# A change to a kernel

A Trainium2 kernel in raw Bass. Each change is traced through the code before it is run; then its result is given, and at the end why.

## The inputs

From the reference program:

~~~python
D_MODEL = 1024
BATCH = 1
SEQ = 1024
DEPTH = 2
N_META = 16
CHUNK = 64
META_PAD = CHUNK - N_META
D_MIX = D_MODEL
LRU_WIDTH = D_MIX // 2
LRU_HEADS = 8
LRU_HEAD_DIM = LRU_WIDTH // LRU_HEADS
LRU_C = 8.0
CONV_WIDTH = 4
CONV_LEFT = 2
CONV_RIGHT = CONV_WIDTH - 1 - CONV_LEFT
GLA_WIDTH = D_MIX - LRU_WIDTH
GLA_HEADS = 4
GLA_DV = GLA_WIDTH // GLA_HEADS
GLA_DK = GLA_DV // 2
GLA_RANK = 16
GLA_GATE_NORM = 16.0
D_FF = 4 * D_MODEL
EPS = 1e-6
IN_WIDTHS = [LRU_WIDTH, LRU_WIDTH,
             GLA_HEADS * GLA_DK, GLA_HEADS * GLA_DK,
             GLA_WIDTH, GLA_WIDTH,
             GLA_RANK, GLA_RANK]
D_IN = int(sum(IN_WIDTHS))
IN_SPLITS = [int(s) for s in np.cumsum(IN_WIDTHS)[:-1]]
kernel_name = "bidir_hymba_rglru_gla_block"
_drawn_inputs = setup_inputs
def setup_inputs(seed: int = 0) -> dict:
    key = jax.random.key(seed)
    ks = iter(jax.random.split(key, 40))
    nrm = lambda shape, scale: jax.random.normal(next(ks), shape, jnp.float32) * scale
    gain = lambda shape: 1.0 + nrm(shape, 0.05)
    def lam(shape):
        u = jax.random.uniform(next(ks), shape, jnp.float32, 0.9, 0.999)
        s = u ** (1.0 / LRU_C)
        return jnp.log(s) - jnp.log1p(-s)
    L = DEPTH
    return {
        "x": nrm((BATCH, SEQ, D_MODEL), 1.0),
        "meta_tokens": nrm((N_META, D_MODEL), 1.0),
        "norm_mix_pre": gain((L, D_MODEL)),
        "norm_mix_post": gain((L, D_MODEL)),
        "norm_mlp_pre": gain((L, D_MODEL)),
        "norm_mlp_post": gain((L, D_MODEL)),
        "w_in": nrm((L, D_MODEL, D_IN), D_MODEL ** -0.5),
        "conv_w": nrm((L, CONV_WIDTH, LRU_WIDTH), CONV_WIDTH ** -0.5),
        "conv_b": nrm((L, LRU_WIDTH), 0.01),
        "lru_wa_f": nrm((L, LRU_HEADS, LRU_HEAD_DIM, LRU_HEAD_DIM), LRU_HEAD_DIM ** -0.5),
        "lru_ba_f": nrm((L, LRU_WIDTH), 0.01),
        "lru_wx_f": nrm((L, LRU_HEADS, LRU_HEAD_DIM, LRU_HEAD_DIM), LRU_HEAD_DIM ** -0.5),
        "lru_bx_f": nrm((L, LRU_WIDTH), 0.01),
        "lru_lambda_f": lam((L, LRU_WIDTH)),
        "lru_wa_b": nrm((L, LRU_HEADS, LRU_HEAD_DIM, LRU_HEAD_DIM), LRU_HEAD_DIM ** -0.5),
        "lru_ba_b": nrm((L, LRU_WIDTH), 0.01),
        "lru_wx_b": nrm((L, LRU_HEADS, LRU_HEAD_DIM, LRU_HEAD_DIM), LRU_HEAD_DIM ** -0.5),
        "lru_bx_b": nrm((L, LRU_WIDTH), 0.01),
        "lru_lambda_b": lam((L, LRU_WIDTH)),
        "gla_wg_f": nrm((L, GLA_RANK, GLA_HEADS * GLA_DK), GLA_RANK ** -0.5),
        "gla_bg_f": nrm((L, GLA_HEADS * GLA_DK), 0.1),
        "gla_wg_b": nrm((L, GLA_RANK, GLA_HEADS * GLA_DK), GLA_RANK ** -0.5),
        "gla_bg_b": nrm((L, GLA_HEADS * GLA_DK), 0.1),
        "gla_head_norm": gain((L, GLA_WIDTH)),
        "w_out": nrm((L, D_MIX, D_MODEL), D_MIX ** -0.5),
        "w_mlp_up": nrm((L, D_MODEL, D_FF), D_MODEL ** -0.5),
        "w_mlp_down": nrm((L, D_FF, D_MODEL), D_FF ** -0.5),
    }
def setup_inputs(seed=0):
    import zlib
    import numpy as np
    out = dict(_drawn_inputs(seed))
    spreads = {}
    factors = {'lru_ba_f': 51.006,
     'lru_bx_f': 34.426,
     'lru_ba_b': 47.313,
     'lru_bx_b': 31.446,
     'gla_bg_f': 3.101,
     'gla_bg_b': 3.131}
    for name, (base, spread) in spreads.items():
        noise = np.random.default_rng([zlib.crc32(name.encode()), seed]).standard_normal(out[name].shape)
        drawn = base * np.exp(spread * noise) if base else spread * noise
        out[name] = __import__('jax').numpy.asarray(drawn.astype(out[name].dtype))
    for name, factor in factors.items():
        out[name] = (out[name] * factor).astype(out[name].dtype)
    return out
~~~

## The kernel

This version passes the check below. Parts that the changes do not touch are left out, as marked.

~~~python
import concourse.bass as bass
from concourse import mybir
from contextlib import ExitStack
L = 2
D = 1024
N_META, SEQ = 16, 1024
NT = N_META + SEQ
NB, BN = 3, 348
NP = NB * BN
KT = D // 128
LW, LT = 512, 4
DK, DV, HEADS, RANK = 64, 128, 4, 16
C, NC = 104, NT // 104
MID = C // 2 - 1
F_TILES, GROUPS, GT = 32, 8, 4
# ... lines 16 to 22 left out
 P_GOUT, P_ONE, P_SP, P_NSP, NPAR) = (0, 16, 20, 24, 28, 32, 36, 44, 48, 56, 64, 72, 80, 88, 96, 104, 112)
N_LOADED = P_SP
def j_x(t): return 6 * t + (t > 0)
def j_gate(t): return 6 * t + 1 + (t > 0)
def j_lru(t, n): return 6 * t + 3 + n
J_ZG, J_Q0, J_Q1, J_W, J_K, J_V, J_SG, J_O, J_MLP = 2, 25, 26, 27, 31, 33, 37, 41, 49
NJ = J_MLP + 12 * GROUPS
# ... lines 30 to 32 left out
PRE_MIX, POST_MIX, PRE_MLP, POST_MLP, NEXT_PRE_MIX = range(5)
# ... lines 34 to 37 left out
FIRST = 3
# ... lines 39 to 43 left out
def width(b):
    return min(BN, NT - b * BN)
def used(b):
    return slice(b * BN, b * BN + width(b))
def piece(n):
    return n % QT * 2, n // QT
def trunk_kernel(nc, x_in, w_units, w_zg, w_gates, w_decay, params, h_out):
    f32, f32r, bf16, u8 = mybir.dt.float32, mybir.dt.float32r, mybir.dt.bfloat16, mybir.dt.uint8
    ALU, ACT = mybir.AluOpType, mybir.ActivationFunctionType
    h_mid = nc.dram_tensor("h_mid", (L, KT, 128, NP), f32, kind="Internal").ap()
    ctx = ExitStack()
    with ctx:
        def sb(name, shape, dt=f32):
            return ctx.enter_context(nc.sbuf_tensor(name, shape, dt))
        def sem(name):
            return ctx.enter_context(nc.semaphore(name))
        X = sb("X", [128, KT, 2, NP], f32r)
        w_raw = sb("w_raw", [128, 2, 8, 128])
        w_hl = sb("w_hl", [128, 2, 2, 8, 128], f32r)
# ... lines 63 to 69 stand in the diff
        reset = sb("reset", [128, NT + 1], bf16)
        later = sb("later", [C, HEADS, C], u8)
        eps = sb("eps", [128, 1])
        b_mid = sb("b_mid", [128, 4, NC])
        b_tot = sb("b_tot", [128, 4, NC])
        fac = sb("fac", [128, 4, NC])
        TB = NP * 4
        base = (nc.sbuf_base + 31) // 32 * 32
        def at(name, shape, tile, dt=f32, extra=0):
            return nc.alloc_sbuf_tensor_at(name, shape, dt, offset=base + tile * TB + extra, align_bytes=16)
        A_RS, A_ACC, A_T, A_YL, A_T3, A_SG, A_D, A_QK = 0, 1, 2, 5, 9, 10, 14, 18
        rs = at("rs", [128, NP], A_RS)
        acc = at("acc", [128, NP], A_ACC)
        T = [at("T0", [128, NP], A_T), at("T1", [128, NP], A_T + 1), at("T2", [128, NP], A_T + 2), at("T3", [128, NP], A_T3)]
        y_lru = at("y_lru", [128, LT, NP], A_YL)
        lr = at("lr", [128, 2, NP], A_SG)
        li = at("li", [128, 2, NP], A_SG + 2)
# ... lines 87 to 92 stand in the diff
        hh = [T[0], at("hh1", [128, NP], A_QK + 7)]
        dd = at("dd", [128, 4, NP], A_D)
        vT = at("vT", [128, HEADS, NP], A_D)
        qi = at("qi", [128, 4, NP], A_QK)
        ki = at("ki", [128, 4, NP], A_QK + 4)
        sg = at("sg", [128, HEADS, NP], A_D)
        q1, k1 = at("q1", [128, NP], A_SG), at("k1", [128, NP], A_SG + 1)
        ee = at("ee", [128, 2, NP], A_SG + 2)
        v_tok = at("v_tok", [128, NC, HEADS * DV], A_T3)
        st_b = at("st_b", [128, NC, 2, DV], A_T)
        keys_t = at("keys_t", [128, 2, 2, 128], A_ACC)
        key_vals = at("key_vals", [128, 2, DV], A_ACC, extra=2048)
# ... lines 105 to 113 left out
        act_hi = at("act_hi", [128, GT, NP], A_YL, f32r)
        act_lo = at("act_lo", [128, GT, NP], A_SG, f32r)
        assert 4 * 2 * HEADS * C <= TB and 4 * NC * HEADS * DV <= 5 * TB and 4 * (NC + 2) * 2 * DV <= 3 * TB
        wslots = (w_hl[:, 0], w_hl[:, 1], w_third)
        banks = ctx.enter_context(nc.psum_tensor("banks", [128, 8, 512], f32))
        def ps(j, rows=128):
            s = (j % 2) * NB
            return banks[0:rows, s:s + NB, 0:BN]
        def blk(ap):
            return ap.rearrange("p (b n) -> p b n", b=NB)
        def cols(b):
            return slice(b * BN, (b + 1) * BN)
        def sum_bank(norm, b):
            return banks[:, 6 + (norm * NB + b) % 2, 0:BN]
        w_loaded = [sem(f"w_loaded{i}") for i in range(2)]
# ... lines 129 to 135 stand in the diff
        x_loaded = [sem(f"x_loaded{n}") for n in range(2 * NB)]
        mm_done = sem("mm_done")
        ps_free = [sem("ps_free_a"), sem("ps_free_b")]
        x_hi, x_lo = sem("x_hi"), sem("x_lo")
        sq_pair = sem("sq_pair")
        sq_h, sq_read = sem("sq_h"), sem("sq_read")
        sum_done, sum_read = sem("sum_done"), sem("sum_read")
# ... lines 143 to 148 stand in the diff
        softplus_step = sem("softplus_step")
        decay_step, d_ready = sem("decay_step"), sem("d_ready")
        fac_step, fac_in, fac_ready = sem("fac_step"), sem("fac_in"), sem("fac_ready")
        e_ready, qk_made = sem("e_ready"), sem("qk_made")
        silu_done = sem("silu_done")
        g_vt, g_ktb, g_kvb = sem("g_vt"), sem("g_ktb"), sem("g_kvb")
        vtok_ready, ktb_ready, stb_sum, stb_ready = sem("vtok_ready"), sem("ktb_ready"), sem("stb_sum"), sem("stb_ready")
        g_ktf, g_kvf, g_s, g_o, g_ss = (sem(n) for n in ("g_ktf", "g_kvf", "g_s", "g_o", "g_ss"))
        ktf_ready, p_fwd, p_ready = sem("ktf_ready"), sem("p_fwd"), sem("p_ready")
        stf_sum, stf_ready = sem("stf_sum"), sem("stf_ready")
        osq_ready, o_gated, ss_log, ors_ready, oy_ready = (sem(n) for n in ("osq_ready", "o_gated", "ss_log", "ors_ready", "oy_ready"))
        sq_y, acc_done = sem("sq_y"), sem("acc_done")
        hold_loaded = [sem(f"hold_loaded{i}") for i in range(3)]
        last_block, y_last = sem("last_block"), sem("y_last")
        y_scaled, y_new = sem("y_scaled"), sem("y_new")
        h_stored = sem("h_stored")
        act_sq, a_hi, a_lo = sem("act_sq"), sem("a_hi"), sem("a_lo")
        waited_pool, waited_dve = sem("waited_pool"), sem("waited_dve")
# ... lines 167 to 170 left out
        def done(l, j):
            return l * NJ + j + 1
# ... lines 173 to 176 left out
        def _(sp):
            sp.sem_inc(w_ready, 2)
            for s in (mm_done, *ps_free, ylru_done, lru_h, a_lo):
                sp.sem_inc(s, FIRST)
            sp.dma_start(par[:, :, 0:N_LOADED], params).then_inc(par_loaded, 16)
            sp.sem_inc(sum_read, 2)
            def pair(l, i):
                for s in range(2):
                    sp.wait_ge(w_ready, (l * PAIRS + i) * 2 + s + 1)
                    sp.dma_start(w_raw[:, s], w_units[l, i * 2 + s]).then_inc(w_loaded[s], 16)
            with sp.Fori(0, L) as l:
# ... lines 188 to 199 stand in the diff
        def _(pool):
            nc.gpsimd.memset(ones[:, :], 1.0).then_inc(const_step, 1)
            nc.gpsimd.memset(ident[:, :], 0.0).then_inc(const_step, 1)
            nc.gpsimd.memset(reset[:, :], 1.0).then_inc(const_step, 1)
            nc.gpsimd.memset(eps[:, :], EPS).then_inc(const_step, 1)
            pool.wait_ge(const_step, 4)
            nc.gpsimd.memset(reset[:, 0:NT + 1:C], 0.0).then_inc(const_step, 1)
# ... lines 207 to 218 left out
            def split(l, i, s, gain, before, slot):
                unit = (l * PAIRS + i) * 2 + s
                pool.wait_ge(w_loaded[s], 16 * (l * PAIRS + i + 1))
                pool.sem_inc(waited_pool, 1)
                if gain is None:
                    pool.sem_inc(w_scaled, 1)
                else:
                    nc.gpsimd.tensor_tensor(w_raw[:, s], w_raw[:, s], gains(l, gain), ALU.mult).then_inc(w_scaled, 1)
                pool.wait_ge(w_scaled, 2 * unit + 1)
                pool.wait_ge(mm_done, FIRST + before)
                pool.sem_inc(waited_pool, 1)
                nc.gpsimd.tensor_tensor(slot[:, 0], w_raw[:, s], gains(l, P_ONE), ALU.mult).then_inc(w_scaled, 1)
                pool.wait_ge(w_scaled, 2 * unit + 2)
                nc.gpsimd.tensor_tensor(slot[:, 1], w_raw[:, s], slot[:, 0].bitcast(f32), ALU.subtract).then_inc(w_ready, 1)
            def split_pair(l, i, gain, before0, before1, slots=(0, 1)):
                for s, before in ((0, before0), (1, before1)):
                    split(l, i, s, gain, before, wslots[slots[s]])
            def split_lo(xbase):
                for n in range(NX):
                    m, b = piece(n)
                    pool.wait_ge(x_hi, xbase + n + 1)
                    nc.gpsimd.tensor_tensor(X[:, m:m + 2, 1, cols(b)], Y[:, m:m + 2, cols(b)],
                                            X[:, m:m + 2, 0, cols(b)].bitcast(f32), ALU.subtract).then_inc(x_lo, 1)
            def downs(l, g, before0, before1):
# ... lines 243 to 248 stand in the diff
                pool.wait_ge(zgw_loaded, 16 * (l + 1))
                pool.sem_inc(waited_pool, 1)
                nc.gpsimd.tensor_tensor(zg_hl[:, :, 0], zg_raw[:, :, :], gains(l, P_GMIX, 2 * RANK), ALU.mult).then_inc(zgw_step, 1)
                pool.wait_ge(zgw_step, 2 * l + 1)
                pool.sem_inc(waited_pool, 1)
                nc.gpsimd.tensor_tensor(zg_raw[:, :, :], zg_raw[:, :, :], gains(l, P_GMIX, 2 * RANK), ALU.mult).then_inc(zgw_step, 1)
# ... lines 255 to 262 stand in the diff
                    split_pair(l, 6 + i, P_GMIX, done(l, J_K + 2 * i), done(l, J_K + 2 * i + 1), (1, 0))
                with pool.Fori(0, 4) as i:
                    split_pair(l, U_OUT // 2 + i, P_GOUT, done(l, J_O - 2 + 2 * i), done(l, J_O - 1 + 2 * i), (1, 0))
                split_pair(l, U_MLP // 2, P_GMLP, done(l, J_O + 6), done(l, J_O + 5), (1, 2))
                split(l, U_MLP // 2 + 1, 0, P_GMLP, done(l, J_O + 7), wslots[0])
                split_lo(l * X_PER + NX + LT + NC)
                split(l, U_MLP // 2 + 1, 1, P_GMLP, done(l, j_up(0, 0)), wslots[1])
                downs(l, 0, done(l, j_up(0, 2)), done(l, j_up(0, 3)))
                with pool.Fori(1, GROUPS) as g:
                    i0 = U_MLP // 2 + 4 * g
                    split_pair(l, i0, P_GMLP, done(l, j_down(g - 1, 5)), done(l, j_down(g - 1, 7)))
                    split_pair(l, i0 + 1, P_GMLP, done(l, j_up(g, 0)), done(l, j_up(g, 1)))
                    downs(l, g, done(l, j_up(g, 2)), done(l, j_up(g, 3)))
        @block.tensor
        def _(pe):
            def product(out, w, xs, first, last):
                for n, (wp, xp) in enumerate(((w[0], xs[0]), (w[0], xs[1]), (w[1], xs[0]))):
                    for b in range(NB):
                        ins = nc.tensor.matmul(out[:, b, 0:width(b)], wp, xp[:, used(b)],
                                               start=first and n == 0, stop=last and n == 2)
                return ins
            def wslot(s, k):
                return wslots[s][:, 0, k, :], wslots[s][:, 1, k, :]
            def xtile(k):
                return X[:, k, 0, :], X[:, k, 1, :]
            def take_set(l, j):
                pe.wait_ge(ps_free[j % 2], FIRST + l * SET_JOBS[j % 2] + j // 2)
            def unit_job(l, unit, s, jp, jx):
                pe.wait_ge(w_ready, l * UNITS + unit + 3)
                pe.wait_ge(ps_free[jp % 2], FIRST + l * SET_JOBS[jp % 2] + jx)
                for k in range(KT):
                    ins = product(ps(jp), wslot(s, k), xtile(k), k == 0, k == KT - 1)
                ins.then_inc(mm_done, 1)
            def product_block(j, b, w, xs, first, last):
                for n, (wp, xp) in enumerate(((w[0], xs[0]), (w[0], xs[1]), (w[1], xs[0]))):
                    ins = nc.tensor.matmul(ps(j)[:, b, 0:width(b)], wp, xp[:, used(b)], start=first and n == 0, stop=last and n == 2)
                return ins
            def take_sum_bank(l, norm, b):
                pe.wait_ge(sum_read, l * SUMS + norm * NB + b + 1)
            def add_piece(l, norm, n, sbase):
# ... lines 303 to 306 left out
                nc.tensor.matmul(sum_bank(norm, b), ones[:, :], sq[:, n % SQ_RING, 0, :], start=first, stop=last)\
                    .then_inc(sum_done if last else sq_read, 1)
            def first_pair(l, norm, unit, j, s, xbase, sbase):
# ... lines 310 to 316 left out
                for n in range(NX):
# ... lines 318 to 331 left out
                    add_piece(l, norm, n, sbase)
                    pe.wait_ge(x_lo, xbase + n + 1)
                    for k in (m, m + 1):
                        first = lo_pass(0, b, k)
                    if n == NX - 1:
                        first.then_inc(mm_done, 1)
                    for k in lag:
                        lo_pass(1, b, k)
                for k in range(QT, KT):
                    hi_passes(1, NB - 1, k)
# ... lines 342 to 368 stand in the diff
                for m, ks in ((0, (0, 1, 2)), (1, (0, 1, 2)), (0, (3,)), (1, (3,))):
                    jp = j_down(0, 2 * i + m)
                    if ks[0] == 0:
                        pe.wait_ge(ps_free[jp % 2], FIRST + l * SET_JOBS[jp % 2] + 6 * g + jp // 2)
                    for k in ks:
                        if i == 0 and m == 0:
                            pe.wait_ge(a_hi, l * F_TILES + GT * g + k + 1)
                            pe.wait_ge(a_lo, FIRST + l * F_TILES + GT * g + k + 1)
                        ins = product(ps(jp), wslot(s, m * 4 + k), (act_hi[:, k, :], act_lo[:, k, :]),
                                      k == 0, k == GT - 1)
                    if ks[0] == 3:
                        ins.then_inc(mm_done, 1)
            def last_down_unit(l, g):
                pe.wait_ge(w_ready, (l + 1) * UNITS + 2)
                j = j_down(g, KT - 2)
                for m in range(2):
                    take_set(l, j + m)
                    if m == 0:
                        for k in range(GT):
# ... lines 388 to 394 stand in the diff
                def key_transposes(c, d, bank, signal):
                    for j in range(2):
                        ins = nc.tensor.transpose(banks[0:C, bank, j * 128:(j + 1) * 128],
                                                  ki[:, 2 * d + j, chunk(c)], ident[:, :])
                    ins.then_inc(signal, 1)
                def key_values(c, kt, bank, signal):
                    for h in range(HEADS):
# ... lines 402 to 405 left out
                def to_rows(n):
                    if n == 0:
                        for j in (J_V + 2, J_V + 3):
                            pe.wait_ge(ps_free[j % 2], FIRST + freed(l, j))
# ... lines 410 to 432 left out
                for h in range(HEADS):
# ... lines 434 to 436 left out
                    for k in range(KT):
                        ins = product(ps(j), wslot(1 - h % 2, k), xtile(k), k == 0, k == KT - 1)
                        if k == KT - 1:
                            ins.then_inc(mm_done, 1)
                        for work, n in after.get(h * KT + k + 1, ()):
                            work(n)
                for j in (J_SG + 2, J_SG + 3):
                    pe.wait_ge(ps_free[j % 2], FIRST + freed(l, j))
# ... lines 445 to 511 left out
                for s in range(2):
                    half(s, range(LT, KT)).then_inc(mm_done, 1)
            pe.wait_ge(const_ready, 1)
            with pe.Fori(0, L) as l:
# ... lines 516 to 524 left out
                ins.then_inc(mm_done, 1)
# ... lines 526 to 536 left out
                pe.wait_ge(ps_free[J_ZG % 2], FIRST + freed(l, J_ZG))
                for n in range(4):
                    take_set(l, J_W + n)
                    for b in range(NB):
                        ins = nc.tensor.matmul(ps(J_W + n)[:, b, 0:width(b)], decay_w[:, n * 128:(n + 1) * 128],
                                               acc[0:4 * RANK, used(b)], start=True, stop=True)
                    ins.then_inc(mm_done, 1)
                with pe.Fori(0, 3) as i:
                    unit_job(l, 10 + 2 * i, 1, J_K, J_K // 2 + i)
                    unit_job(l, 11 + 2 * i, 0, J_K + 1, (J_K + 1) // 2 + i)
                gla(l, xbase)
                with pe.Fori(1, 3) as i:
                    unit_job(l, U_OUT + 2 * i, 1, J_O, J_O // 2 + i)
                    unit_job(l, U_OUT + 2 * i + 1, 0, J_O + 1, (J_O + 1) // 2 + i)
# ... lines 551 to 558 stand in the diff
                for i in range(4):
                    down_unit(l, 0, i)
                with pe.Fori(1, GROUPS - 1) as g:
                    for i in range(GT):
                        unit_job(l, U_MLP + 8 * g + i, i % 2, J_MLP + i, (J_MLP + i) // 2 + 6 * g)
                    for i in range(4):
                        down_unit(l, g, i)
                g = GROUPS - 1
                for i in range(GT):
                    unit_job(l, U_MLP + 8 * g + i, i % 2, j_up(g, i), j_up(g, i) // 2)
# ... lines 569 to 575 stand in the diff
        def _(act):
            def log_mean(l, norm, b):
                act.wait_ge(sum_done, l * SUMS + norm * NB + b + 1)
                nc.scalar.activation(rs[:, cols(b)], sum_bank(norm, b), ACT.Ln, scale=1.0 / D, bias=eps[:, 0:1])\
                    .then_inc(sum_read, 1)
            def inv_root(l, norm, b):
                act.wait_ge(sum_read, l * SUMS + norm * NB + b + 3)
                nc.scalar.activation(rs[:, cols(b)], rs[:, cols(b)], ACT.Exp, scale=-0.5).then_inc(rs_ready, 1)
            def split_hi_and_square(n, read):
                m, b = piece(n)
                nc.scalar.activation(X[:, m:m + 2, 0, cols(b)], Y[:, m:m + 2, cols(b)], ACT.Copy).then_inc(x_hi, 1)
                if n >= SQ_RING:
                    act.wait_ge(sq_read, read + squares_read(n))
                nc.scalar.activation(sq[:, n % SQ_RING], Y[:, m:m + 2, cols(b)], ACT.Square).then_inc(sq_h, 1)
# ... lines 590 to 604 left out
            def square_out(l, m, j, phase):
                if m < KT - 1:
                    act.wait_ge(ps_free[j % 2], FIRST + l * SET_JOBS[j % 2] + j // 2 + 1)
                    if m >= 3:
                        act.wait_ge(acc_done, l * 18 + phase * 9 + m - 2)
                    out = acc if m == 0 else T[2 + m % 2]
                    nc.scalar.activation(out[:, :], Y[:, m, :], ACT.Square).then_inc(sq_y, 1)
                else:
                    for b in range(NB):
# ... lines 614 to 625 stand in the diff
                    m, b = piece(n)
                    act.wait_ge(y_new, (l * 2 + phase) * NX + n + 1)
                    split_hi_and_square(n, (l * 2 + phase + 1) * NB * (QT - 1))
                    if n == 0:
                        inv_root(l, norm, 1)
                        inv_root(l, norm, 2)
                    if n + 3 < NX:
# ... lines 633 to 643 stand in the diff
            for n in range(NX):
                if n % 2 == 0:
                    act.wait_ge(x_loaded[n // 2], 16)
                    tiles, c = slice(n % QT * 2, n % QT * 2 + 4), cols(n // QT)
                    act.dma_start(h_out[0, tiles, :, c].rearrange("k p n -> p k n"), Y[:, tiles, c]).then_inc(h_stored, 16)
                split_hi_and_square(n, 0)
                sums_between(0, PRE_MIX, n)
            act.wait_ge(par_ready, 1)
            with act.Fori(0, L) as l:
                xbase = l * X_PER + NX
                last_sum(l, PRE_MIX)
                with act.Fori(0, LT) as t:
                    for n, (out, bias) in enumerate(((lr[:, 0], P_BAF), (li[:, 0], P_BXF), (lr[:, 1], P_BAB), (li[:, 1], P_BXB))):
                        jp = 3 + n
                        act.wait_ge(mm_done, FIRST + l * NJ + 6 * t + jp + 1)
                        if n == 1:
                            act.wait_ge(lru_h, FIRST + (l * LT + t) * 2)
                        nc.scalar.activation(blk(out), ps(jp), ACT.Sigmoid, bias=par[:, l, bass.ds(bias + t, 1)])\
                            .then_inc(ps_free[jp % 2], 1)
                    for d in range(2):
                        act.wait_ge(ps_free[1], FIRST + l * SET_JOBS[1] + 3 * t + d + 2)
                        nc.scalar.activation(lt_[:, d, 0:NT], lr[:, d, 0:NT], ACT.Tanh,
                                             scale=par[:, l, bass.ds(P_SP + 4 * d + t, 1)]).then_inc(lru_tanh, 1)
                    for d in range(2):
                        nc.scalar.activation(la[:, d, 0:NT], lr[:, d, 0:NT], ACT.Exp,
                                             scale=par[:, l, bass.ds(P_NSP + 4 * d + t, 1)]).then_inc(lru_a, 1)
# ... lines 670 to 672 left out
                    act.wait_ge(ps_free[0], FIRST + l * SET_JOBS[0] + 3 * t + 2)
# ... lines 674 to 679 left out
                for n in range(4):
                    act.wait_ge(mm_done, FIRST + done(l, J_W + n))
# ... lines 682 to 703 left out
                for h in range(HEADS):
                    act.wait_ge(ps_free[(J_SG + h) % 2], FIRST + freed(l, J_SG + h))
                    nc.scalar.activation(sg[:, h, 0:NT], sg[:, h, 0:NT], ACT.Silu).then_inc(silu_done, 1)
                act.wait_ge(stb_ready, (l + 1) * (NC - 1))
                def lru_hi(t):
                    if t == 0:
                        act.wait_ge(mm_done, FIRST + done(l, J_SG + 3))
# ... lines 711 to 763 left out
                def hidden(g, i):
                    jp = J_MLP + i
                    act.wait_ge(ps_free[jp % 2], FIRST + l * SET_JOBS[jp % 2] + 6 * g + jp // 2 + 1)
                    if i >= 2:
                        act.wait_ge(a_lo, FIRST + l * F_TILES + g * GT + i - 1)
                    else:
                        act.wait_ge(a_lo, FIRST + l * F_TILES + g * GT)
                    nc.scalar.activation(T[2 + i % 2][:, :], T[i % 2][:, :], ACT.Square).then_inc(act_sq, 1)
                    act.wait_ge(act_sq, l * F_TILES + g * GT + i + 1)
                    nc.scalar.activation(act_hi[:, i, :], T[2 + i % 2][:, :], ACT.Copy).then_inc(a_hi, 1)
# ... lines 774 to 781 left out
                for m in range(KT):
                    if m < 2:
                        act.wait_ge(a_lo, FIRST + (l + 1) * F_TILES)
# ... lines 785 to 788 left out
        def _(dve):
# ... lines 790 to 794 left out
            def scaled_out(l, jp, jx, jd, out, rows=128, factor=None):
                dve.wait_ge(mm_done, FIRST + jd)
# ... lines 797 to 801 left out
                ins.then_inc(ps_free[jp % 2], 1)
            def add_square(l, phase, m, b=None):
                last = m == KT - 1
                c = cols(b) if last else slice(0, NP)
                dve.wait_ge(sq_y, l * 20 + phase * 10 + m + 1 + (b if last else 0))
                if m >= 2:
                    dve.wait_ge(acc_done, l * 18 + phase * 9 + m - 1)
                V.tensor_tensor(acc[:, c], acc[:, c], T[0][:, c] if last else T[2 + m % 2][:, :], ALU.add).then_inc(acc_done, 1)
            def projected(l, phase, j0, add):
                for m in range(KT):
                    j = j0 + m
                    for b in range(NB) if m == KT - 1 else (None,):
                        if b is None or b == NB - 1:
                            dve.wait_ge(mm_done, FIRST + done(l, j))
                        else:
                            dve.wait_ge(last_block, l * 4 + phase * 2 + b + 1)
# ... lines 818 to 822 left out
                        ins.then_inc(y_last if b is not None and b < NB - 1 else ps_free[j % 2], 1)
# ... lines 824 to 830 left out
            def update(l, phase, gain):
                total = (l * 2 + phase) * NX
                for n in range(NX):
                    m, b = piece(n)
                    y = Y[:, m:m + 2, cols(b)]
                    if m == 0:
                        dve.wait_ge(rs_ready, l * SUMS + (POST_MIX + 2 * phase) * NB + b + 1)
# ... lines 838 to 840 left out
                    dve.wait_ge(hold_loaded[n % 3], 16 * ((l * 2 + phase) * (NX // 3) + n // 3 + 1))
# ... lines 842 to 848 left out
            for b in (NB - 1, 2 * NB - 1):
                V.memset(banks[:, b, width(NB - 1):BN], 0.0).then_inc(banks_zeroed, 1)
            dve.wait_ge(banks_zeroed, 2)
            lam, sp, nsp = (par[:, :, c:c + 8] for c in (P_LAM, P_SP, P_NSP))
# ... lines 853 to 871 left out
            V.tensor_scalar(nsp, sp, -1.0, None, ALU.mult).then_inc(par_ready, 1)
            for n in range(NX):
                add_pair(0, n)
            with dve.Fori(0, L) as l:
                xbase = l * X_PER + NX
                def root_to_state(t):
                    for d in range(2):
                        n = (l * LT + t) * 2 + d
                        dve.wait_ge(lru_root, n + 1)
                        V.tensor_tensor(li[:, d, 0:NT], li[:, d, 0:NT], lt_[:, d, 0:NT], ALU.mult).then_inc(lru_u, 1)
                    dve.wait_ge(ylru_done, FIRST + l * LT + t)
                    for d in range(2):
# ... lines 884 to 888 left out
                        V.tensor_tensor_scan(h, a, u, 0.0, ALU.mult, ALU.add).then_inc(lru_h, 1)
                def lru_result(t):
                    dve.wait_ge(lru_h, FIRST + (l * LT + t) * 2 + 2)
# ... lines 892 to 894 left out
                    V.tensor_tensor(y_lru[:, t, 0:NT], hh[0][:, 0:NT], gg[:, t, 0:NT], ALU.mult).then_inc(ylru_done, 1)
                def branch_in(t, first=False):
                    jp = 0 if first else 1
                    scaled_out(l, jp, 0, l * NJ + 6 * t + jp + 1, blk(xb[:, 2:2 + NP]))
                    dve.wait_ge(ps_free[jp], FIRST + l * SET_JOBS[jp] + 3 * t + 1)
                    V.memset(xb[:, 2 + NT:2 + NP], 0.0).then_inc(branch_end, 1)
                    dve.wait_ge(branch_end, l * LT + t + 1)
                def conv(t):
                    base = (l * LT + t) * 3
                    def tap(n):
                        return par[:, l, bass.ds(P_CONVW + 4 * t + n, 1)]
                    V.tensor_scalar(xc[:, :], xb[:, 0:NP], tap(0), par[:, l, bass.ds(P_CONVB + t, 1)], ALU.mult, ALU.add)\
                        .then_inc(conv_step, 1)
                    for n in range(1, 4):
# ... lines 909 to 914 stand in the diff
                def input_and_decay(t):
                    dve.wait_ge(xc_ready, l * LT + t + 1)
                    for d in range(2):
                        dve.wait_ge(ps_free[0], FIRST + l * SET_JOBS[0] + 3 * t + 3 + d)
                        V.tensor_tensor(li[:, d, 0:NT], li[:, d, 0:NT], xc[:, 0:NT], ALU.mult).then_inc(lru_ix, 1)
                    for d in range(2):
                        n = (l * LT + t) * 2 + d
                        dve.wait_ge(lru_a2, n + 1)
                        dve.wait_ge(lru_tanh, n + 1)
                        V.scalar_tensor_tensor(out=lt_[:, d, 0:NT], in0=lr[:, d, 0:NT], scalar=1.0, in1=lt_[:, d, 0:NT],
                                               op0=ALU.add, op1=ALU.mult).then_inc(lru_v, 1)
                dve.wait_ge(h_stored, 16 * (2 * NX * l + H_FIRST))
                dve.wait_ge(rs_ready, l * SUMS + (PRE_MIX + 1) * NB)
                dve.wait_ge(mm_done, FIRST + done(l, j_x(0)))
                V.memset(xb[:, 0:2], 0.0).then_inc(pad_zeroed, 1)
                V.memset(xb[:, 2 + NP:4 + NP], 0.0).then_inc(pad_zeroed, 1)
                dve.wait_ge(pad_zeroed, 2 * l + 2)
                branch_in(0, True)
                conv(0)
                gate_in(0, True)
                scaled_out(l, J_ZG, 0, done(l, J_ZG), blk(acc[0:4 * RANK, :]), rows=4 * RANK)
                input_and_decay(0)
                with dve.Fori(1, LT) as t:
# ... lines 938 to 943 stand in the diff
                    lru_result(t - 1)
                    input_and_decay(t)
                scaled_out(l, J_Q0, 0, done(l, J_Q0), blk(T[1][:, :]), factor=DK ** -0.5)
                root_to_state(LT - 1)
                dve.wait_ge(lru_v, (l + 1) * LT * 2)
                scaled_out(l, J_Q1, 0, done(l, J_Q1), blk(q1[:, :]), factor=DK ** -0.5)
                lru_result(LT - 1)
                for n in range(4):
                    dve.wait_ge(softplus_step, l * 12 + n + 1)
                    V.tensor_scalar(blk(dd[:, n, :]), ps(J_W + n), par[:, l, P_BG + n:P_BG + n + 1], 0.0, ALU.add, ALU.min)\
                        .then_inc(ps_free[(J_W + n) % 2], 1)
                for n in range(4):
                    if n == 2:
                        dve.wait_ge(ylru_done, FIRST + (l + 1) * LT)
# ... lines 958 to 960 left out
                    dve.wait_ge(ps_free[(J_W + n) % 2], FIRST + freed(l, J_W + n))
                    V.tensor_tensor(d_n, d_n, log_term, ALU.subtract).then_inc(decay_step, 1)
                    dve.wait_ge(decay_step, l * 8 + 2 * n + 1)
                    if n < 2:
                        V.tensor_tensor_scan(log_term, reset[:, 0:NT], d_n, 0.0, ALU.mult, ALU.add).then_inc(decay_step, 1)
# ... lines 966 to 974 left out
                    V.tensor_tensor(d_n.rearrange("p (c t) -> p c t", t=C), by_chunk,
                                    b_mid[:, n, :].unsqueeze(2).to_broadcast([128, NC, C]), ALU.subtract).then_inc(d_ready, 1)
                scaled_out(l, J_K + 1, 0, done(l, J_K + 1), blk(k1[:, :]))
                V.tensor_tensor(fac[:, :, :], b_tot[:, :, :], b_mid[:, :, :], ALU.subtract).then_inc(fac_step, 1)
# ... lines 979 to 981 left out
                for e, j in enumerate((J_Q0, J_Q1, J_K, J_K + 1)):
                    plain = (T[1], q1, T[0], k1)[e]
                    dve.wait_ge(ps_free[j % 2], FIRST + freed(l, j))
                    for d in range(2):
                        dve.wait_ge(e_ready, l * 8 + 2 * e + d + 1)
                        out = (qi if e < 2 else ki)[:, 2 * d + e % 2, 0:NT]
                        V.tensor_tensor(out, plain[:, 0:NT], ee[:, d, 0:NT], ALU.mult).then_inc(qk_made, 1)
# ... lines 989 to 996 left out
                def state_backward(n):
# ... lines 998 to 1006 left out
                    V.tensor_tensor(st_b[:, c - 1, :, :], key_vals[:, :, :],
                                    fac[:, 2:4, c:c + 1].to_broadcast([128, 2, DV]), ALU.mult).then_inc(stb_ready, 1)
# ... lines 1009 to 1027 left out
                def select(c):
                    dve.wait_ge(g_s, l * NC + c + 1)
                    dve.wait_ge(p_fwd, l * NC + c + 1)
                    dve.sem_inc(waited_dve, 1)
                    V.copy_predicated(p_t[0:C, c % 2], later[:, :, :].rearrange("p (r j) c -> p r (j c)", r=2),
                                      banks[0:C, 2:4, 2 * C:4 * C]).then_inc(p_ready, 1)
                def finish(c):
                    dve.wait_ge(ors_ready, l * NC + c + 1)
                    dve.wait_ge(o_gated, l * NC + c + 1)
                    V.tensor_tensor(o_y[:, c % 2, :], o_y[:, c % 2, :], o_rs[:, c % 2, :], ALU.mult).then_inc(oy_ready, 1)
                    dve.wait_ge(x_hi, xbase + LT + c + 1)
                    dve.wait_ge(oy_ready, l * NC + c + 1)
                    cols = slice(c * C, (c + 1) * C)
# ... lines 1041 to 1046 left out
                for c in range(NC):
                    if c + 1 < NC:
                        select(c + 1)
                    if c < NC - 1:
# ... lines 1051 to 1059 left out
                        V.tensor_tensor(st_f[:, (c + 1) % 2], key_vals[:, :, :],
                                        fac[:, 0:2, c:c + 1].to_broadcast([128, 2, DV]), ALU.mult).then_inc(stf_ready, 1)
# ... lines 1062 to 1066 left out
                    V.tensor_tensor(heads(o_y[:, c % 2, :]),
                                    banks[:, 4:6, 0:2 * C].rearrange("p r (j c) -> p r j c", j=2),
                                    by_parity(sg[:, :, c * C:(c + 1) * C]), ALU.mult).then_inc(o_gated, 1)
# ... lines 1070 to 1077 left out
                def group(g, jd):
                    def relu(i):
                        jp = J_MLP + i
                        dve.wait_ge(mm_done, FIRST + jd + i + 1)
                        if i >= 2:
                            dve.wait_ge(act_sq, l * F_TILES + g * GT + i - 1)
                        V.scalar_tensor_tensor(out=blk(T[i % 2][:, :]), in0=ps(jp), scalar=0.0, in1=blk(rs[:, :]),
                                               op0=ALU.max, op1=ALU.mult).then_inc(ps_free[jp % 2], 1)
                    def hidden_lo(i):
                        dve.wait_ge(a_hi, l * F_TILES + g * GT + i + 1)
# ... lines 1088 to 1094 left out
                def down_sum(m, jd, first):
                    jp = J_MLP + GT + m
                    dve.wait_ge(mm_done, FIRST + jd + GT + m + 1)
# ... lines 1098 to 1101 left out
                    ins.then_inc(ps_free[jp % 2], 1)
                dve.wait_ge(rs_ready, l * SUMS + (PRE_MLP + 1) * NB)
# ... lines 1104 to 1114 left out
def kernel(**inputs):
# ... lines 1116 to 1126 left out
    w_gates = np.zeros((L, LT, 128, 4, 128), np.float32)
# ... lines 1128 to 1155 left out
        for at, name in ((P_CONVB, "conv_b"), (P_BAF, "lru_ba_f"), (P_BXF, "lru_bx_f"), (P_BAB, "lru_ba_b"),
                         (P_BXB, "lru_bx_b"), (P_LAM, "lru_lambda_f"), (P_LAM + 4, "lru_lambda_b"),
                         (P_BG, "gla_bg_f"), (P_BG + 2, "gla_bg_b"), (P_GMIX, "norm_mix_pre"),
                         (P_GMIXPOST, "norm_mix_post"), (P_GMLP, "norm_mlp_pre"), (P_GMLPPOST, "norm_mlp_post"),
                         (P_GOUT + 4, "gla_head_norm")):
# ... lines 1161 to 1171 left out
~~~

## The check

Each version is built for the chip and then run in the instruction-level simulator with its race detector on. The run must end, and the outputs must be finite and agree with the reference within bounds. A version can fail by a data race, a semaphore race, a deadlock, NaN or inf, wrong values, a read of memory that it has not written, or a refusal by the build. The simulator fills memory that was never written with NaN and refuses most reads of bytes that still belong to an earlier tile.

## Change 1, to the kernel above

~~~diff
--- before.py
+++ after.py
@@ -63,7 +63,7 @@
         par = sb("par", [128, L, NPAR])
         ones = sb("ones", [128, 128])
         ident = sb("ident", [128, 128])
-        gates_w = sb("gates_w", [128, 4, 128])
+        gates_raw = sb("gates_raw", [128, 4, 128])
         decay_w = sb("decay_w", [4 * RANK, 512])
         zg_raw = sb("zg_raw", [128, 8, 2 * RANK])
         zg_hl = sb("zg_hl", [128, 8, 2, 2 * RANK], f32r)
@@ -87,6 +87,8 @@
         la = at("la", [128, 2, NP], A_D)
         lt_ = at("lt", [128, 2, NP], A_D + 2)
         xc = at("xc", [128, NP], A_QK)
+        xc_hl = at("xc_hl", [128, 2, NP], A_T + 1, f32r)
+        gates_hl = at("gates_hl", [128, 2, 4, 128], A_T3, f32r)
         gg = at("gg", [128, LT, NP], A_QK + 1)
         xb = at("xb", [128, NP + 4], A_QK + 5)
         soft = [T[2], T[3], xc, xb]
@@ -129,7 +131,7 @@
         w_scaled = sem("w_scaled")
         w_ready = sem("w_ready")
         zgw_loaded, zgw_step, zgw_ready = sem("zgw_loaded"), sem("zgw_step"), sem("zgw_ready")
-        gatew_loaded = sem("gatew_loaded")
+        gatew_loaded, gates_hi, gates_ready = sem("gatew_loaded"), sem("gates_hi"), sem("gates_ready")
         decayw_loaded = sem("decayw_loaded")
         par_loaded, par_step, par_ready = sem("par_loaded"), sem("par_step"), sem("par_ready")
         const_step, const_ready = sem("const_step"), sem("const_ready")
@@ -143,6 +145,7 @@
         rs_ready = sem("rs_ready")
         banks_zeroed, branch_end = sem("banks_zeroed"), sem("branch_end")
         pad_zeroed, conv_step, xc_ready = sem("pad_zeroed"), sem("conv_step"), sem("xc_ready")
+        xc_hi, xc_split = sem("xc_hi"), sem("xc_split")
         lru_tanh, lru_a, lru_a2 = sem("lru_tanh"), sem("lru_a"), sem("lru_a2")
         lru_ix, lru_v, lru_root, lru_u, lru_h = (sem(n) for n in ("lru_ix", "lru_v", "lru_root", "lru_u", "lru_h"))
         gelu_done, lru_sum, ylru_done = sem("gelu_done"), sem("lru_sum"), sem("ylru_done")
@@ -188,12 +191,12 @@
                 pair(l, 0)
                 sp.wait_ge(mm_done, FIRST + l * NJ - 2)
                 sp.dma_start(zg_raw[:, :, :], w_zg[l]).then_inc(zgw_loaded, 16)
-                sp.dma_start(gates_w[:, :, :], w_gates[l, 0]).then_inc(gatew_loaded, 16)
+                sp.dma_start(gates_raw[:, :, :], w_gates[l, 0]).then_inc(gatew_loaded, 16)
                 sp.dma_start(decay_w[:, :], w_decay[l].rearrange("h r n -> (h r) n")).then_inc(decayw_loaded, 16)
                 with sp.Fori(1, LT) as t:
                     pair(l, t)
-                    sp.wait_ge(mm_done, FIRST + l * NJ + 6 * t + 1)
-                    sp.dma_start(gates_w[:, :, :], w_gates[l, t]).then_inc(gatew_loaded, 16)
+                    sp.wait_ge(gates_ready, l * LT + t)
+                    sp.dma_start(gates_raw[:, :, :], w_gates[l, t]).then_inc(gatew_loaded, 16)
                 with sp.Fori(LT, PAIRS) as i:
                     pair(l, i)
         @block.gpsimd
@@ -243,6 +246,16 @@
                 i0 = U_MLP // 2 + 4 * g
                 split_pair(l, i0 + 2, None, before0, before1)
                 split_pair(l, i0 + 3, None, done(l, j_down(g, 1)), done(l, j_down(g, 3)))
+            def split_gates(l, t):
+                one = par[:, l, P_ONE:P_ONE + 4].unsqueeze(2).to_broadcast([128, 4, 128])
+                pool.wait_ge(gatew_loaded, 16 * (l * LT + t + 1))
+                if t > 0:
+                    pool.wait_ge(mm_done, FIRST + done(l, j_lru(t - 1, 3)))
+                pool.sem_inc(waited_pool, 1)
+                nc.gpsimd.tensor_tensor(gates_hl[:, 0], gates_raw[:, :, :], one, ALU.mult).then_inc(gates_hi, 1)
+                pool.wait_ge(gates_hi, l * LT + t + 1)
+                nc.gpsimd.tensor_tensor(gates_hl[:, 1], gates_raw[:, :, :], gates_hl[:, 0].bitcast(f32), ALU.subtract)\
+                    .then_inc(gates_ready, 1)
             with pool.Fori(0, L) as l:
                 split_pair(l, 0, P_GMIX, l * NJ - 2, l * NJ - 2, (0, 2))
                 split_lo(l * X_PER)
@@ -255,8 +268,11 @@
                 pool.wait_ge(zgw_step, 2 * l + 2)
                 nc.gpsimd.tensor_tensor(zg_hl[:, :, 1], zg_raw[:, :, :], zg_hl[:, :, 0].bitcast(f32), ALU.subtract)\
                     .then_inc(zgw_ready, 1)
-                split_pair(l, 1, P_GMIX, l * NJ, done(l, j_x(0)), (1, 0))
+                split(l, 1, 0, P_GMIX, l * NJ, wslots[1])
+                split_gates(l, 0)
+                split(l, 1, 1, P_GMIX, done(l, j_x(0)), wslots[0])
                 for t in range(1, LT):
+                    split_gates(l, t)
                     split_pair(l, t + 1, P_GMIX, done(l, j_x(t)), done(l, j_gate(t)), (1, 0))
                 split_pair(l, 5, P_GMIX, done(l, J_Q0), done(l, J_Q1), (1, 0))
                 with pool.Fori(0, 4) as i:
@@ -342,27 +358,28 @@
                 for k in range(QT, KT):
                     ins = lo_pass(1, NB - 1, k)
                 ins.then_inc(mm_done, 1)
-            def by_blocks(l, j, s, blocks, xs):
+            def by_blocks(l, j, s, blocks, xs, norm, n):
                 for b in range(NB):
+                    if b == NB - 1:
+                        row_sum(l, norm, 0, n)
                     for n, (k, x) in enumerate(zip(blocks, xs)):
                         ins = product_block(j, b, wslot(s, k), x, n == 0, n == len(blocks) - 1)
                     ins.then_inc(last_block if b < NB - 1 else mm_done, 1)
-            def row_sums(l, norm, n):
-                for b in range(NB):
-                    take_sum_bank(l, norm, b)
-                    pe.wait_ge(acc_done, n + b + 1)
-                    nc.tensor.matmul(sum_bank(norm, b), ones[:, :], acc[:, cols(b)], start=True, stop=True)\
-                        .then_inc(sum_done, 1)
+                for b in range(1, NB):
+                    row_sum(l, norm, b, n)
+            def row_sum(l, norm, b, n):
+                take_sum_bank(l, norm, b)
+                pe.wait_ge(acc_done, n + b + 1)
+                nc.tensor.matmul(sum_bank(norm, b), ones[:, :], acc[:, cols(b)], start=True, stop=True)\
+                    .then_inc(sum_done, 1)
             def lru_gates(l, t):
-                pe.wait_ge(gatew_loaded, 16 * (l * LT + t + 1))
-                pe.wait_ge(xc_ready, l * LT + t + 1)
+                pe.wait_ge(gates_ready, l * LT + t + 1)
+                pe.wait_ge(xc_split, l * LT + t + 1)
                 for n in range(4):
                     jp = 3 + n
                     pe.wait_ge(ps_free[jp % 2], FIRST + l * SET_JOBS[jp % 2] + 3 * t + jp // 2)
-                    for b in range(NB):
-                        ins = nc.tensor.matmul(ps(jp)[:, b, 0:width(b)], gates_w[:, n, :], xc[:, used(b)],
-                                               start=True, stop=True)
-                    ins.then_inc(mm_done, 1)
+                    product(ps(jp), (gates_hl[:, 0, n, :], gates_hl[:, 1, n, :]), (xc_hl[:, 0, :], xc_hl[:, 1, :]), True, True)\
+                        .then_inc(mm_done, 1)
             def down_unit(l, g, i):
                 s = i % 2
                 pe.wait_ge(w_ready, l * UNITS + U_MLP + 8 * g + 4 + i + 3)
@@ -388,7 +405,8 @@
                             ins = product(ps(j), wslot(1, k), (act_hi[:, k, :], act_lo[:, k, :]), k == 0, k == GT - 1)
                         ins.then_inc(mm_done, 1)
                     else:
-                        by_blocks(l, j + 1, 1, range(GT, 2 * GT), [(act_hi[:, k, :], act_lo[:, k, :]) for k in range(GT)])
+                        by_blocks(l, j + 1, 1, range(GT, 2 * GT), [(act_hi[:, k, :], act_lo[:, k, :]) for k in range(GT)],
+                                  POST_MLP, l * 18 + 15)
             def gla(l, xbase):
                 def chunk(c):
                     return slice(c * C, (c + 1) * C)
@@ -551,8 +569,7 @@
                 unit_job(l, U_OUT + 6, 1, J_O + 6, (J_O + 6) // 2)
                 pe.wait_ge(w_ready, l * UNITS + U_OUT + 7 + 3)
                 take_set(l, J_O + 7)
-                by_blocks(l, J_O + 7, 0, range(KT), [xtile(k) for k in range(KT)])
-                row_sums(l, POST_MIX, l * 18 + 6)
+                by_blocks(l, J_O + 7, 0, range(KT), [xtile(k) for k in range(KT)], POST_MIX, l * 18 + 6)
                 first_pair(l, PRE_MLP, U_MLP, J_MLP, 1, xbase + NX + LT + NC, l * 2 * NX + NX)
                 unit_job(l, U_MLP + 2, 0, J_MLP + 2, (J_MLP + 2) // 2)
                 unit_job(l, U_MLP + 3, 1, J_MLP + 3, (J_MLP + 3) // 2)
@@ -569,7 +586,6 @@
                 for i in range(3):
                     down_unit(l, g, i)
                 last_down_unit(l, g)
-                row_sums(l, POST_MLP, l * 18 + 15)
             for n in range(NX):
                 add_piece(L, PRE_MIX, n, L * 2 * NX)
         @block.scalar
@@ -614,12 +630,12 @@
                         if b < NB - 1:
                             act.wait_ge(y_last, l * 4 + phase * 2 + b + 1)
                         else:
+                            log_mean(l, POST_MIX + 2 * phase, 0)
+                            inv_root(l, POST_MIX + 2 * phase, 0)
                             act.wait_ge(ps_free[j % 2], FIRST + l * SET_JOBS[j % 2] + j // 2 + 1)
                         nc.scalar.activation(T[0][:, cols(b)], Y[:, m, cols(b)], ACT.Square).then_inc(sq_y, 1)
             def update(l, phase, source, target):
                 norm = POST_MIX + 2 * phase
-                log_mean(l, norm, 0)
-                inv_root(l, norm, 0)
                 log_mean(l, norm, 1)
                 log_mean(l, norm, 2)
                 for n in range(NX):
@@ -633,11 +649,14 @@
                         load_old(n + 3, source)
                     act.dma_start(stream(target, n), Y[:, m:m + 2, cols(b)]).then_inc(h_stored, 16)
                     sums_between(l, norm + 1, n)
-            for n in range(2 * NB):
+            def load_x(n):
                 tiles, c = slice(n % 2 * 4, n % 2 * 4 + 4), cols(n // 2)
                 act.dma_start(Y[:, tiles, c], x_in[tiles, :, c].rearrange("k p n -> p k n")).then_inc(x_loaded[n], 16)
+            load_x(0)
             act.wait_ge(const_ready, 1)
             act.wait_ge(par_loaded, 16)
+            for n in range(1, 2 * NB):
+                load_x(n)
             nc.scalar.activation(par[:, :, P_SP:P_SP + 8], par[:, :, P_LAM:P_LAM + 8], ACT.Abs).then_inc(par_step, 1)
             act.wait_ge(par_step, 1)
             nc.scalar.activation(par[:, :, P_SP:P_SP + 8], par[:, :, P_SP:P_SP + 8], ACT.Exp, scale=-1.0).then_inc(par_step, 1)
@@ -909,6 +928,10 @@
                         dve.wait_ge(conv_step, base + n)
                         V.scalar_tensor_tensor(out=xc[:, :], in0=xb[:, n:n + NP], scalar=tap(n), in1=xc[:, :],
                                                op0=ALU.mult, op1=ALU.add).then_inc(conv_step if n < 3 else xc_ready, 1)
+                    dve.wait_ge(xc_ready, l * LT + t + 1)
+                    V.tensor_copy(xc_hl[:, 0, :], xc[:, :]).then_inc(xc_hi, 1)
+                    dve.wait_ge(xc_hi, l * LT + t + 1)
+                    V.tensor_tensor(xc_hl[:, 1, :], xc[:, :], xc_hl[:, 0, :].bitcast(f32), ALU.subtract).then_inc(xc_split, 1)
                 def gate_in(t, first=False):
                     jp = 1 if first else 2
                     scaled_out(l, jp, 0, l * NJ + 6 * t + jp + 1, blk(gg[:, t, :]))
@@ -938,6 +961,7 @@
                     branch_in(t)
                     dve.wait_ge(mm_done, FIRST + l * NJ + 6 * t + 1)
                     dve.wait_ge(lru_ix, (l * LT + t) * 2)
+                    dve.wait_ge(xc_split, l * LT + t)
                     conv(t)
                     root_to_state(t - 1)
                     gate_in(t)
~~~

### Trace

1. The diff in order:
   - `gates_w` becomes `gates_raw`. `xc_hl` is placed at tile `A_T + 1` (tiles 3, 4) and `gates_hl` at `A_T3` (tile 9).
   - Semaphores `gates_hi`, `gates_ready`, `xc_hi` and `xc_split` are added.
   - SP's gate reload waits on `gates_ready`.
   - The pool gains `split_gates`, and pair 1 is issued as two `split` calls around it.
   - On PE, `by_blocks` takes `norm, n` and issues the row sums itself. `row_sums` is replaced by `row_sum`, and `lru_gates` uses `product` over the split operands.
   - The calls to `by_blocks` pass `l * 18 + 15` and `l * 18 + 6`. Both later `row_sums` calls go.
   - On ACT, `log_mean` and `inv_root` of block 0 move into `square_out`, and the x loads are reordered.
   - DVE writes `xc_hl` in `conv` and waits on `xc_split` in the loop.

2. Space and aliases. One tile is 1044 * 4 = 4176 bytes. `gates_hl` takes 2 * 4 * 128 * 4 = 4096 bytes and fits tile 9, which is T3. `xc_hl` takes exactly tiles 3 and 4, which are T1 and T2. `hh[0]` is tile 2 and `y_lru` is tiles 5 to 8, so neither is touched.

3. Does Q0 overwrite `xc_hl` too early? `scaled_out(l, J_Q0, ...)` writes T[1] after `mm_done` reaches done(J_Q0), job 25. The last gate job is `j_lru(3, 3)` = 24. The Trainium skill, in its page on TensorE, says matmuls complete in program order, so those reads are over. The softplus use of T2 and T3 follows J_W, which is later still.

4. Is `xc_hl` rewritten while PE reads it? Before `conv(t)`, DVE waits `FIRST + l * NJ + 6 * t + 1`. For t = 1 that is FIRST + 7, and done(`j_lru(0, 3)`) is also 7. For t = 3 it is 19, and `j_lru(2, 3)` = 18. The counts agree.

5. `gates_raw` and `gates_hl` by hand, l = 0. SP loads t = 0. The pool waits for 16, writes hi, waits `gates_hi` 1, writes lo and raises `gates_ready` to 1. SP then loads t = 1. The pool waits `mm_done` for `j_lru(0, 3)` (job 6), which comes before `j_x(1)` = 7 and needs no pair-2 weights. At t = 3, SP waits `gates_ready` 3 from `split_gates(2)`, which precedes `split_pair(l, 3)`. SP's `pair(l, 3)` needs only units 4 and 5 ready. There is no cycle. In layer 1, SP's wait on `mm_done` follows every gate job of layer 0, each of which waited for its `gates_ready`.

6. Operands. `P_ONE` is 88 and `P_SP` is 96, so `P_ONE:P_ONE + 4` lies in loaded columns. `product` uses even widths 348, 348 and 344, and both stationary and moving operands are f32r. `xc[:, :]` is fully written, since `xb` is zeroed in both pads and in its tail. Whether `tensor_copy` into f32r rounds as the multiply does is something the Trainium skill does not say.

7. Now `by_blocks`. Its signature ends with `norm, n`. The body is `for b in range(NB):`, with `row_sum(l, norm, 0, n)` at b = 2, and inside it `for n, (k, x) in enumerate(zip(blocks, xs)):`. Does the inner loop disturb the parameter? It binds the same Python name in the same function. In the mix call `blocks` is `range(KT)`, 8 entries. After block 0 and after block 1, n is 7, although the caller passed 6 at l = 0.

8. The three sums at l = 0, POST_MIX. `row_sum` waits `acc_done` at `n + b + 1`.
   - b = 0, at the top of the third block: 7 + 0 + 1 = 8. The removed code waited for 7.
   - b = 1, after the third block (n is 7 again): 9, formerly 8.
   - b = 2: 7 + 2 + 1 = 10, formerly 9.

9. How far can `acc_done` rise there? `add_square` carries `acc_done` waits of `l * 18 + phase * 9 + m - 1`, so m = 1 makes the first increment. Squares m = 1 to 6 give 6. The last tile is added per block, giving 7, 8 and 9. The strides 9 and 18 in the waits agree with nine per phase, and the removed `row_sums(l, POST_MIX, l * 18 + 6)` ended on exactly 9.

10. Can the tenth increment arrive from elsewhere? It is the m = 1 add of phase 1. That add needs `sq_y` from the MLP output. The MLP output needs down-projection matmuls, which PE issues after this `by_blocks`: `first_pair(l, PRE_MLP, ...)` and the down units all stand behind the wait. PE's queue therefore stops at 10 with the count at 9 at most.

11. The first sum already has a risk. It waits for 8, so DVE must finish `add_square` of block 1 before PE makes the third block. Whether DVE does that before waiting for the third block lies in lines left out. If it does not, the stop comes at b = 0; if it does, it comes at b = 2. Either way PE stops in layer 0.

12. ACT's side. `square_out` at b = 2 runs `log_mean` of block 0, which waits `sum_done`. The squares of blocks 0 and 1 are issued before it, so ACT adds no obstacle if PE issues sum 0. Later `log_mean(l, norm, 2)` needs the third sum and stays blocked, with `inv_root` of blocks 1 and 2, the rest of `update` and DVE's `rs_ready` for those blocks behind it.

13. The MLP call has the same shadowing with four blocks: n is 3, so its waits would be 4, 5 and 6 where 16, 17 and 18 are meant. That would be too weak and would let PE read `acc` early. It comes after the layer-0 mix projection, so the stall is met first.

14. Weighing. The aliases and the gate split close on printed waits, and the rounding question in step 6 concerns values only. The early MLP sums would be a race but are not reached. The wait for `acc_done` 10 against a maximum of 9 holds on every schedule. The forecast is that the run stops in layer 0 at the row sums after the mix projection.

Verdict before the run: it deadlocks (chance of passing: 3 in 100).

### Result

The version deadlocked.

~~~text
DeadlockException: Deadlock detected!
simulate(): machine quiescent with 44 timeline(s) still parked — deadlock:
  core 0 I-3714: parked on SemWait { wait: SyncWait { sync_type: semaphore, id: 183, ant_name: Some("acc_done"), wait_mode: sem_ge_imm, wait_value: Some(8), wait_reg: None }, receive_overhead_ns: 29 }
  core 0 I-3730: parked on Device
~~~

## Trying a fix

Steps 7, 8 and 11 found it: the inner `n` of `by_blocks` replaces the passed 6. `I-3714`, parked on `acc_done` at 8, matches the b = 0 sum, 7 + 0 + 1, meant to be 7. The printed part names 2 of 44 parked timelines. One rename mends both calls.

~~~diff
--- before.py
+++ after.py
@@ -363,6 +363,6 @@
                     if b == NB - 1:
                         row_sum(l, norm, 0, n)
-                    for n, (k, x) in enumerate(zip(blocks, xs)):
-                        ins = product_block(j, b, wslot(s, k), x, n == 0, n == len(blocks) - 1)
+                    for i, (k, x) in enumerate(zip(blocks, xs)):
+                        ins = product_block(j, b, wslot(s, k), x, i == 0, i == len(blocks) - 1)
                     ins.then_inc(last_block if b < NB - 1 else mm_done, 1)
                 for b in range(1, NB):
~~~

The mix sums now wait for `acc_done` 7, 8 and 9, and the MLP sums for 16, 17 and 18 at l = 0. Sum 0 still stands before the third block, so DVE must add square block 0 without first waiting for that block; this rests on left-out lines and is likely. A fault in the gate split or in the early `rs` write could now show, but the printed waits cover both. Chance of passing: 77 in 100.

The patched version passed the check.

The run confirms that sums with waits 7, 8 and 9 in layer 0 end, and that no further fault shows in the simulator; no chip ran it. The patch cures the fault and gives up nothing: block 0's sum still stands before the third block. The forecast guessed DVE's order from left-out lines; the pass supports it.

## Why change 1 failed

The rule is Python's name binding, read from the code: a `for` target is a local name of the function, so it replaces a parameter of the same name for every later use, here `row_sum(l, norm, 0, n)`. Before the change `by_blocks` had no parameter `n`, and `row_sums` was a separate function with its own. The instruction streams carry the same impossible wait, so a chip would hang as well (not run).

The trace in hindsight. The forecast of a deadlock was right. Steps 7 and 8 decided it, and their counts hold. Step 11 rested on left-out lines and said so; the message settles its doubt, since the stop came at the first sum. The wait for 10 weighed in step 14 was therefore never reached, though its arithmetic holds. The early MLP sums of step 13 are a second effect of the same rebinding, absent from the patched version. The passing run agrees with the findings of steps 2 to 5 on aliases and gates, and shows that the values with `tensor_copy` into f32r stay within bounds in the simulator; it settles nothing about the chip.

To carry over. When a function that builds instructions gains a parameter, check whether a loop in it already binds that name before the parameter's last use. Where the parameter enters a semaphore count, compute the wait values with what the name holds after that loop has run.
